# GLA chunk products rewritten: per-head partition slices for the scores, and one inter-chunk product against a block-diagonal state held in persistent tiles

A Trainium2 kernel in Tile, reviewed for correctness before it was run.

## The reference

~~~python
import math
import jax, jax.numpy as jnp
from jax import lax
import numpy as np
D_MODEL = 1024
BATCH = 1
SEQ = 1024
DEPTH = 2
MEM_LEN = 256
EPS = 1e-6
GLA_HEADS = 4
GLA_DV = 96
GLA_DK = 48
GLA_QK = GLA_HEADS * GLA_DK
GLA_WIDTH = GLA_HEADS * GLA_DV
GLA_GATE_RANK = 16
GLA_TAU = 16.0
GLA_CHUNK = 64
CONV_WIDTH = 256
CONV_K = 3
MLA_HEADS = 6
MLA_NOPE = 64
MLA_ROPE = 32
MLA_V = 64
MLA_Q_RANK = 256
MLA_KV_RANK = 256
MLA_WIDTH = MLA_HEADS * MLA_V
ROPE_BASE = 10000.0
Q_BLOCK = 128
D_MIX = GLA_WIDTH + CONV_WIDTH + MLA_WIDTH
MEM_HEADS = 4
MEM_HEAD_DIM = 128
MEM_INNER = MEM_HEADS * MEM_HEAD_DIM
IN_SPLITS = (GLA_QK, GLA_QK, GLA_WIDTH, GLA_GATE_RANK, GLA_WIDTH,
             CONV_WIDTH, CONV_WIDTH, CONV_WIDTH, CONV_WIDTH,
             MLA_Q_RANK, MLA_KV_RANK, MLA_ROPE, MLA_WIDTH)
IN_WIDTH = sum(IN_SPLITS)
kernel_name = 'hybrid_gla_shortconv_mla_memory_trunk'
def _split_points():
    pts, acc = [], 0
    for s in IN_SPLITS[:-1]:
        acc += s
        pts.append(acc)
    return pts
def rms_norm(x, g):
    xf = x.astype(jnp.float32)
    y = xf * lax.rsqrt(jnp.mean(xf * xf, axis=-1, keepdims=True) + EPS)
    return (y * g.astype(jnp.float32)).astype(x.dtype)
def rope_tables(positions):
    inv_freq = 1.0 / (ROPE_BASE ** (jnp.arange(0, MLA_ROPE, 2, dtype=jnp.float32) / MLA_ROPE))
    ang = positions.astype(jnp.float32)[..., None] * inv_freq
    return jnp.cos(ang), jnp.sin(ang)
def apply_rope(x, cos, sin):
    half = MLA_ROPE // 2
    xf = x.astype(jnp.float32)
    x1, x2 = xf[..., :half], xf[..., half:]
    c, s = cos[:, :, None, :], sin[:, :, None, :]
    return jnp.concatenate([x1 * c - x2 * s, x2 * c + x1 * s], axis=-1).astype(x.dtype)
def gla_chunked(q, k, v, log_a):
    B, S, H, dk = q.shape
    dv = v.shape[-1]
    C = GLA_CHUNK
    N = S // C
    def chunks(t):
        return t.astype(jnp.float32).reshape(B, N, C, H, t.shape[-1]).transpose(0, 3, 1, 2, 4)
    qf = chunks(q) * (dk ** -0.5)
    kf, vf, la = chunks(k), chunks(v), chunks(log_a)
    b = jnp.cumsum(la, axis=3)
    b_last = b[:, :, :, -1:, :]
    q_dec = qf * jnp.exp(b)
    k_inv = kf * jnp.exp(-b)
    k_end = kf * jnp.exp(b_last - b)
    mask = jnp.tril(jnp.ones((C, C), dtype=bool))
    A = jnp.einsum('bhncd,bhnjd->bhncj', q_dec, k_inv)
    A = jnp.where(mask, A, 0.0)
    o_intra = jnp.einsum('bhncj,bhnjv->bhncv', A, vf)
    U = jnp.einsum('bhncd,bhncv->bhndv', k_end, vf)
    decay = jnp.exp(b_last[:, :, :, 0, :])
    def step(state, inp):
        u, d = inp
        return d[..., None] * state + u, state
    init = jnp.zeros((B, H, dk, dv), jnp.float32)
    _, s_prev = lax.scan(step, init, (U.transpose(2, 0, 1, 3, 4), decay.transpose(2, 0, 1, 3)))
    s_prev = s_prev.transpose(1, 2, 0, 3, 4)
    o_inter = jnp.einsum('bhncd,bhndv->bhncv', q_dec, s_prev)
    o = o_intra + o_inter
    return o.transpose(0, 2, 3, 1, 4).reshape(B, S, H, dv)
def causal_attention_blocks(q, k, v, scale):
    B, S, H, D = q.shape
    Dv = v.shape[-1]
    nb = S // Q_BLOCK
    qb = q.reshape(B, nb, Q_BLOCK, H, D).transpose(1, 0, 2, 3, 4)
    key_pos = jnp.arange(S)
    def one_block(args):
        qblk, start = args
        s = jnp.einsum('bqhd,bkhd->bhqk', qblk, k).astype(jnp.float32) * scale
        qpos = start + jnp.arange(Q_BLOCK)
        allowed = key_pos[None, :] <= qpos[:, None]
        s = jnp.where(allowed, s, -1e30)
        p = jax.nn.softmax(s, axis=-1).astype(v.dtype)
        return jnp.einsum('bhqk,bkhd->bqhd', p, v)
    out = lax.map(one_block, (qb, jnp.arange(nb) * Q_BLOCK))
    return out.transpose(1, 0, 2, 3, 4).reshape(B, S, H, Dv)
def hybrid_mixer(xn, cos, sin, w_in, gla_w_gate, gla_b_gate, gla_norm, conv_w,
                 mla_q_norm, mla_w_uq, mla_kv_norm, mla_w_ukv, w_out):
    B, S, _ = xn.shape
    proj = xn @ w_in
    (gq, gk, gv, glr, ggate, cc, cb, ch, cgate,
     cq, ckv, kr, mgate) = jnp.split(proj, _split_points(), axis=-1)
    z = glr @ gla_w_gate + gla_b_gate
    log_a = (jax.nn.log_sigmoid(z.astype(jnp.float32)) / GLA_TAU).reshape(B, S, GLA_HEADS, GLA_DK)
    o_gla = gla_chunked(gq.reshape(B, S, GLA_HEADS, GLA_DK),
                        gk.reshape(B, S, GLA_HEADS, GLA_DK),
                        gv.reshape(B, S, GLA_HEADS, GLA_DV), log_a)
    o_gla = rms_norm(o_gla, gla_norm).astype(xn.dtype).reshape(B, S, GLA_WIDTH)
    o_gla = o_gla * jax.nn.silu(ggate)
    u = cc * ch
    conv = lax.conv_general_dilated(u, conv_w[:, None, :].astype(u.dtype), window_strides=(1,),
                                    padding=[(CONV_K - 1, 0)],
                                    dimension_numbers=('NWC', 'WIO', 'NWC'),
                                    feature_group_count=CONV_WIDTH)
    o_conv = cb * conv * jax.nn.silu(cgate)
    qh = (rms_norm(cq, mla_q_norm) @ mla_w_uq).reshape(B, S, MLA_HEADS, MLA_NOPE + MLA_ROPE)
    q_full = jnp.concatenate([qh[..., :MLA_NOPE], apply_rope(qh[..., MLA_NOPE:], cos, sin)], axis=-1)
    kvh = (rms_norm(ckv, mla_kv_norm) @ mla_w_ukv).reshape(B, S, MLA_HEADS, MLA_NOPE + MLA_V)
    k_rope = apply_rope(kr.reshape(B, S, 1, MLA_ROPE), cos, sin)
    k_full = jnp.concatenate([kvh[..., :MLA_NOPE],
                              jnp.broadcast_to(k_rope, (B, S, MLA_HEADS, MLA_ROPE))], axis=-1)
    v_mla = kvh[..., MLA_NOPE:]
    o_mla = causal_attention_blocks(q_full, k_full, v_mla, 1.0 / math.sqrt(MLA_NOPE + MLA_ROPE))
    o_mla = o_mla.reshape(B, S, MLA_WIDTH) * jax.nn.silu(mgate)
    return jnp.concatenate([o_gla, o_conv, o_mla], axis=-1) @ w_out
def memory_cross_attention(hn, mem, norm_mem, wq, wk, wv, wo):
    B, S, _ = hn.shape
    M = mem.shape[1]
    memn = rms_norm(mem, norm_mem)
    q = (hn @ wq).reshape(B, S, MEM_HEADS, MEM_HEAD_DIM)
    k = (memn @ wk).reshape(B, M, MEM_HEADS, MEM_HEAD_DIM)
    v = (memn @ wv).reshape(B, M, MEM_HEADS, MEM_HEAD_DIM)
    s = jnp.einsum('bshd,bmhd->bhsm', q, k).astype(jnp.float32) / math.sqrt(MEM_HEAD_DIM)
    p = jax.nn.softmax(s, axis=-1).astype(v.dtype)
    o = jnp.einsum('bhsm,bmhd->bshd', p, v).reshape(B, S, MEM_INNER)
    return o @ wo
def setup_inputs(seed: int = 0) -> dict:
    key = jax.random.key(seed)
    ks = jax.random.split(key, 24)
    f32 = jnp.float32
    def dense(k, fan_in, fan_out):
        return jax.random.normal(k, (DEPTH, fan_in, fan_out), f32) * (fan_in ** -0.5)
    def gain(k, n):
        return 1.0 + 0.02 * jax.random.normal(k, (DEPTH, n), f32)
    x = jax.random.normal(ks[0], (BATCH, SEQ, D_MODEL), f32)
    mem = jax.random.normal(ks[1], (BATCH, MEM_LEN, D_MODEL), f32)
    offset = jax.random.randint(ks[2], (BATCH, 1), 0, 1024, dtype=jnp.int32)
    positions = jnp.arange(SEQ, dtype=jnp.int32)[None, :] + offset
    return {
        'x': x,
        'mem': mem,
        'positions': positions,
        'norm_mix': gain(ks[3], D_MODEL),
        'w_in': dense(ks[4], D_MODEL, IN_WIDTH),
        'gla_w_gate': dense(ks[5], GLA_GATE_RANK, GLA_QK),
        'gla_b_gate': 0.02 * jax.random.normal(ks[6], (DEPTH, GLA_QK), f32),
        'gla_norm': gain(ks[7], GLA_DV),
        'conv_w': jax.random.normal(ks[8], (DEPTH, CONV_K, CONV_WIDTH), f32) * (CONV_K ** -0.5),
        'mla_q_norm': gain(ks[9], MLA_Q_RANK),
        'mla_w_uq': dense(ks[10], MLA_Q_RANK, MLA_HEADS * (MLA_NOPE + MLA_ROPE)),
        'mla_kv_norm': gain(ks[11], MLA_KV_RANK),
        'mla_w_ukv': dense(ks[12], MLA_KV_RANK, MLA_HEADS * (MLA_NOPE + MLA_V)),
        'w_out': dense(ks[13], D_MIX, D_MODEL),
        'norm_xattn': gain(ks[14], D_MODEL),
        'norm_mem': gain(ks[15], D_MODEL),
        'mem_wq': dense(ks[16], D_MODEL, MEM_INNER),
        'mem_wk': dense(ks[17], D_MODEL, MEM_INNER),
        'mem_wv': dense(ks[18], D_MODEL, MEM_INNER),
        'mem_wo': dense(ks[19], MEM_INNER, D_MODEL),
        'norm_final': 1.0 + 0.02 * jax.random.normal(ks[20], (D_MODEL,), f32),
    }
def reference(x, mem, positions, norm_mix, w_in, gla_w_gate, gla_b_gate, gla_norm, conv_w,
              mla_q_norm, mla_w_uq, mla_kv_norm, mla_w_ukv, w_out, norm_xattn, norm_mem,
              mem_wq, mem_wk, mem_wv, mem_wo, norm_final):
    cos, sin = rope_tables(positions)
    h = x
    for l in range(DEPTH):
        h = h + hybrid_mixer(rms_norm(h, norm_mix[l]), cos, sin, w_in[l], gla_w_gate[l],
                             gla_b_gate[l], gla_norm[l], conv_w[l], mla_q_norm[l], mla_w_uq[l],
                             mla_kv_norm[l], mla_w_ukv[l], w_out[l])
        h = h + memory_cross_attention(rms_norm(h, norm_xattn[l]), mem, norm_mem[l],
                                       mem_wq[l], mem_wk[l], mem_wv[l], mem_wo[l])
    return rms_norm(h, norm_final)
_drawn_inputs = setup_inputs
def setup_inputs(seed=0):
    import zlib
    import numpy as np
    out = dict(_drawn_inputs(seed))
    spreads = {}
    factors = {'gla_b_gate': 8.0,
     'gla_norm': 5.538,
     'mla_q_norm': 8.0,
     'mla_kv_norm': 8.0,
     'norm_xattn': 8.0,
     'norm_mem': 8.0,
     'norm_final': 2.95}
    for name, (base, spread) in spreads.items():
        noise = np.random.default_rng([zlib.crc32(name.encode()), seed]).standard_normal(out[name].shape)
        drawn = base * np.exp(spread * noise) if base else spread * noise
        out[name] = __import__('jax').numpy.asarray(drawn.astype(out[name].dtype))
    for name, factor in factors.items():
        out[name] = (out[name] * factor).astype(out[name].dtype)
    return out
~~~

## The kernel before

This version passed the check below.

Parts that the change does not touch are left out, as marked.

~~~python
import math
from contextlib import ExitStack, nullcontext
import numpy as np
import concourse.bass as bass
import concourse.tile as tile
from concourse import mybir
from concourse._compat import with_exitstack
F32 = mybir.dt.float32
F32R = mybir.dt.float32r
I32 = mybir.dt.int32
U32 = mybir.dt.uint32
AF = mybir.ActivationFunctionType
ALU = mybir.AluOpType
AX = mybir.AxisListType
P = 128
D = 1024
S = 1024
NT = S // P
KT = D // P
DEPTH = 2
MEM = 256
EPS = 1e-6
DK = 48
DV = 96
CH = 64
TAU = 16.0
HEADS = 6
MHEADS = 4
SCALE = 1.0 / math.sqrt(96)
XSCALE = 1.0 / math.sqrt(128)
NWIN = 25
NEG = -1e30
def weave(*gens):
    live = [[g, n, 0.0] for g, n in gens]
    while live:
        for item in list(live):
            item[2] += item[1]
            while item[2] >= 1.0:
                item[2] -= 1.0
                try:
                    next(item[0])
                except StopIteration:
                    live.remove(item)
                    break
def chain(*gens):
    for g in gens:
        yield from g
def run(g):
    for _ in g:
        pass
BUFS = {"s": 60, "p": 9, "pt": 4, "tq": 1, "gt": 4}
BANKS = {"mm": 1, "S": 4, "t": 2, "v": 1}
PAIR = {
    "q1": ("t", "mm"), "k1": ("v", "S"), "gv": ("S", "v"), "gg": ("S", "v"), "mg": ("mm", "t"),
    "conv0": ("mm", "S"), "conv1": ("S", "t"), "lat0": ("mm", "S"), "lat1": ("v", "t"),
    "op": ("S", "t"), "xo": ("t", "S"), "xq0": ("S", "S"), "xq": ("mm", "S"), "mk": ("mm", "t"),
    "mv": ("mm", "S"), "fin": ("v", "t"),
}
ON_VECTOR = {
    "win": (3,), "acc": (0, 2), "conv": (0, 2), "gla": (1, 3), "q": (0,), "mla": (0, 2),
    "wk": (0, 2), "wv": (0, 2), "wq": (0, 2),
}
class Trunk:
    def __init__(self, ctx, tc, A, depth=DEPTH, dbg=None):
        self.tc = tc
        self.nc = tc.nc
        self.A = A
        self.depth = depth
        self.dbg = dbg or {}
        self.cp = ctx.enter_context(tc.tile_pool(name="cp", bufs=1))
        self.sp = ctx.enter_context(tc.tile_pool(name="sp", bufs=1))
        self.wp = ctx.enter_context(tc.tile_pool(name="wp", bufs=1))
        self.mp = ctx.enter_context(tc.tile_pool(name="mp", bufs=1))
        self.dp = ctx.enter_context(tc.tile_pool(name="dp", bufs=1, space=bass.MemoryType.DRAM))
        self.pp = ctx.enter_context(tc.tile_pool(name="pp", bufs=1, space=bass.MemoryType.PSUM))
    def g(self, name, dtype=F32, tag="s", shape=None):
        return self.sp.tile(shape or [P, 512], dtype, tag=tag, bufs=BUFS[tag], name=name)
    def g2(self, name, dtype=F32, tag="s"):
        return [self.g(f"{name}_{c}", dtype, tag) for c in range(2)]
    def parts(self, name):
        return self.g2(name + "_h", F32R), self.g2(name + "_l", F32R)
    def psum(self, tag, name, shape=None):
        return self.pp.tile(shape or [P, 512], F32, tag=tag, bufs=BANKS[tag], name=name)
    def small(self, name, n=4):
        return self.mp.tile([P, n], F32, tag="small", bufs=16, name=name)
    def wraw(self, ap, shape, name):
        raw = self.wp.tile(shape, F32, tag="wr", bufs=2, name=name + "_r")
        self.nc.sync.dma_start(raw, ap)
        return raw
    def wsplit(self, raw, shape, name, eng=None, pin=False):
        hi = self.wp.tile(shape, F32R, tag="w", bufs=6, name=name + "_h")
        lo = self.wp.tile(shape, F32R, tag="w", bufs=6, name=name + "_l")
        ins = self.nc.scalar.copy(hi, raw)
        if pin:
            self.tc.keep_in_program_order(ins)
        n = shape[1]
        step = max(1, n // 2)
        for a in range(0, n, step):
            b = slice(a, a + step)
            self.sub(eng or self.nc.gpsimd, lo[:, b], raw[:, b], hi[:, b])
        return hi, lo
    def wload(self, ap, shape, name, eng=None):
# ... lines 103 to 106 left out
    def pick(self, what, n):
        return self.nc.vector if n % 4 in ON_VECTOR[what] else self.nc.gpsimd
    def sub(self, eng, lo, src, hi):
        return eng.tensor_tensor(lo, src, hi.bitcast(F32), op=ALU.subtract)
    def mul(self, eng, out, a, b):
        eng.tensor_tensor(out, a, b, op=ALU.mult)
    def split(self, hi, lo, src, g=None, eng=None):
        nc = self.nc
        eng = eng or nc.vector
        if g is None:
            nc.scalar.copy(hi, src)
            self.sub(eng, lo, src, hi)
        else:
            nc.scalar.activation(hi, src, AF.Copy, scale=g)
            nc.vector.scalar_tensor_tensor(lo, src, g, hi.bitcast(F32), op0=ALU.mult, op1=ALU.subtract)
    def setup(self):
        self.apart = False
        nc, A, cp = self.nc, self.A, self.cp
        nc.scalar.preload_act_table_set("natural_log_exp_and_others")
        one = self.g("one", tag="pt", shape=[P, P])
        nc.vector.memset(one, 1.0)
        self.ones = cp.tile([P, P], F32R, name="ones")
        nc.vector.tensor_copy(self.ones, one)
        self.eps = cp.tile([P, 1], F32, name="eps")
        nc.vector.memset(self.eps, EPS)
        self.gains = cp.tile([P, A["gains"].shape[1]], F32, name="gains")
        nc.sync.dma_start(self.gains, A["gains"])
        self.ngbias = cp.tile([P, 2 * DEPTH], F32, name="ngbias")
    def setup2(self):
        nc, A, cp = self.nc, self.A, self.cp
        self.ident = cp.tile([P, P], F32, name="ident")
        nc.sync.dma_start(self.ident, A["c_ident"])
        self.tri = cp.tile([P, P], F32, name="tri")
        nc.sync.dma_start(self.tri, A["c_tri"])
        self.gmask = cp.tile([P, P], F32, name="gmask")
        nc.sync.dma_start(self.gmask, A["c_gmask"])
        cm = self.g("cmaskr", tag="pt", shape=[P, 256])
        nc.sync.dma_start(cm, A["c_cmask"])
        self.cmask = cp.tile([P, 256], mybir.dt.bfloat16, name="cmask")
        nc.vector.tensor_copy(self.cmask, cm)
        dup = self.g("dupr", tag="pt", shape=[P, P])
        nc.sync.dma_start(dup, A["c_dup"])
        self.dup = cp.tile([P, P], F32R, name="dup")
        nc.vector.tensor_copy(self.dup, dup)
        for l in range(self.depth):
            o = GOFF[(l, "gbias")]
            nc.vector.tensor_scalar(self.ngbias[:, 2 * l : 2 * l + 2], self.gains[:, o : o + 2], -1.0, None, op0=ALU.mult)
        self.atb = []
        for i in range(2):
            a = cp.tile([P, 2 * P], F32, name=f"atb{i}")
            nc.gpsimd.memset(a, 0.0)
            self.atb.append(a)
        self.atn = 0
    def gain(self, l, what, i=0):
        off = GOFF[(l, what)] + i
        return self.gains[:, off : off + 1]
    def rope_args(self):
        nc, A, cp = self.nc, self.A, self.cp
        self.te = cp.tile([P, S], F32, name="te")
        self.to = cp.tile([P, S], F32, name="to")
        posi = self.g("posi", I32, "p")
        for c in range(2):
            nc.sync.dma_start(
                posi[64 * c : 64 * c + 64], A["positions"][:, c * 512 : c * 512 + 512].broadcast_to([64, 512])
            )
        e = nc.vector
        ang = self.g("ang", tag="p")
        nc.vector.tensor_copy(ang, posi)
        o = GOFF["rope"]
        invf, ca, cb, cc = (self.gains[:, o + i : o + i + 1] for i in range(4))
        e.tensor_scalar(ang, ang, invf, 1.0, op0=ALU.mult, op1=ALU.mult)
        n = self.g("ropen", tag="p")
        magic = 1.5 * 2.0**23
        for inv, pieces in RED:
            e.tensor_scalar(n, ang, inv, magic, op0=ALU.mult, op1=ALU.add)
            e.tensor_scalar(n, n, -magic, 1.0, op0=ALU.add, op1=ALU.mult)
            for c in pieces:
                e.scalar_tensor_tensor(ang, n, -c, ang, op0=ALU.mult, op1=ALU.add)
        nc.scalar.activation(n, ang, AF.Abs)
        e.tensor_scalar(ang, ang, cb, cc, op0=ALU.mult, op1=ALU.add)
        e.scalar_tensor_tensor(ang, n, ca, ang, op0=ALU.mult, op1=ALU.add)
        pi = float(np.float32(math.pi))
        if pi > math.pi:
            pi = float(np.nextafter(np.float32(pi), np.float32(0)))
        e.tensor_scalar(ang, ang, pi, -pi, op0=ALU.min, op1=ALU.max)
        e.memset(self.te[0:64], 1.0)
        e.memset(self.to[64:128], 1.0)
        self.ang = ang
    def rope_tables(self):
        nc = self.nc
        for c in range(2):
            cs = slice(c * 512, c * 512 + 512)
            src = self.ang[64 * c : 64 * c + 64]
            nc.scalar.activation(self.te[64:128, cs], src, AF.Sin)
            nc.scalar.activation(self.to[0:64, cs], src, AF.Sin)
        ins = nc.scalar.preload_act_table_set("natural_log_exp_and_others")
        self.tc.keep_in_program_order(ins)
    def rstd_half(self, acc, out, n, name, scale=None, tag="mm", behind=None):
        nc = self.nc
        hi, lo = self.norm_parts(acc, name)
        with self.tc.issue_after(behind) if behind is not None else nullcontext():
            self.norm_sums(hi, lo, out, n, name, scale, tag)
    def norm_parts(self, acc, name):
        hi, lo = self.g(f"{name}_ah", F32R, "pt"), self.g(f"{name}_al", F32R, "pt")
        self.split(hi, lo, acc)
        return hi, lo
    def norm_sums(self, hi, lo, out, n, name, scale, tag, pin=False):
        nc = self.nc
        ps = self.psum(tag, f"{name}_ms")
        for i, part in enumerate((hi, lo)):
            ins = nc.tensor.matmul(ps, self.ones, part, start=i == 0, stop=i == 1)
            if pin:
                self.pin(ins)
        nc.scalar.activation(out, ps, AF.Ln, scale=1.0 / n, bias=self.eps)
        nc.scalar.activation(out, out, AF.Exp, scale=-0.5)
        if scale is not None:
            nc.vector.tensor_scalar(out, out, scale, None, op0=ALU.mult)
    def begin_stream(self, l, what):
        self.xn = []
        self.acc = None
        self.norm_of = (l, what)
    def absorb(self, m, ht, c, name, src=None, acc_eng=None, tag="pt"):
        nc = self.nc
        l, what = self.norm_of
        if c == 0:
            self.xn.append(([None, None], [None, None]))
            if m == 0:
                self.acc = self.g2(f"{name}_acc", tag="p")
        for i, n in enumerate("hl"):
            self.xn[m][i][c] = self.g(f"{name}_x{m}_{n}{c}", F32R)
        xh, xl = self.xn[m]
        s = ht if src is None else src
        self.split(xh[c], xl[c], s, self.gain(l, what, m))
        if m == 0:
            nc.scalar.activation(self.acc[c], s, AF.Square)
        else:
# ... lines 243 to 246 left out
            )
        nc.sync.dma_start(self.hd[m][c], ht)
    def mm3(self, ps, a, b, first, last, **k):
        nc = self.nc
        nc.tensor.matmul(ps, a[0], b[0], start=first, stop=False, **k)
        nc.tensor.matmul(ps, a[0], b[1], start=False, stop=False, **k)
        self.last_mm = nc.tensor.matmul(ps, a[1], b[0], start=False, stop=last, **k).ins
    def proj(self, ps, w, xs, c):
        n = len(xs)
# ... lines 256 to 258 left out
    def prelude(self):
        nc, A = self.nc, self.A
        self.hd = [[self.dp.tile([P, 512], F32, name=f"hd{m}_{c}") for c in range(2)] for m in range(KT)]
# ... lines 262 to 285 left out
        self.wfirst = [
            [self.wp.tile([P, KT, P], F32R, tag="w", bufs=6, name=f"win0_{i}_{n}") for n in "hl"] for i in range(3)
        ]
        def split_w(f, i):
            hi, lo = (t[:, 4 * f : 4 * f + 4] for t in self.wfirst[i])
            self.pin(nc.scalar.copy(hi, raws[i, f]))
            self.pin(self.sub(nc.vector, lo, raws[i, f], hi))
        self.split_w = split_w
    def pin(self, ins):
        return self.tc.keep_in_program_order(ins)
    def first_products(self):
        nc = self.nc
        self.gq[0], self.gk[0], self.vf[0] = (self.g2(n) for n in ("gq0_0", "gk0_0", "vf0_0"))
        dst = (self.gq[0], self.gk[0], self.vf[0])
        tags = (("S", "S"), ("S", "S"), ("mm", "v"))
        names = ("gq0_0", "gk0_0", "gv0_0")
        pss = [[None, None] for _ in range(3)]
        self.begin_stream(0, "mix")
        self.acc = self.g2("h0_acc", tag="p")
        self.x1 = self.xn = [self.parts(f"h0_x{m}") for m in range(KT)]
        self.R = self.acc
        def parts(m, c):
            hi, lo = (t[c] for t in self.xn[m])
            src, gain = self.xr[m, c], self.gain(0, "mix", m)
            self.pin(nc.scalar.activation(hi, src, AF.Copy, scale=gain))
            self.pin(nc.vector.scalar_tensor_tensor(
                lo, src, gain, hi.bitcast(F32), op0=ALU.mult, op1=ALU.subtract
            ))
        def square(m, c):
# ... lines 315 to 318 left out
        def product(i, c, *ks):
            for k in ks:
# ... lines 321 to 324 left out
                for n, (u, v) in enumerate(((0, 0), (0, 1), (1, 0))):
                    self.last_mm = self.pin(nc.tensor.matmul(
                        pss[i][c], a[u], b[v], start=k + n == 0, stop=(k, n) == (KT - 1, 2)
                    )).ins
        def evict(c):
            for i in range(3):
                self.pin(nc.vector.tensor_tensor(dst[i][c], pss[i][c], self.R[c], op=ALU.mult))
        parts(0, 0)
        self.split_w(0, 0)
# ... lines 334 to 363 left out
        for k in range(5):
            square(k, 1)
            product(0, 1, k)
            product(1, 1, k)
        self.norm_sums(nh, nl, self.R[0], D, "n1_0_0", None, "t", pin=True)
        for k in range(5, KT):
            square(k, 1)
# ... lines 371 to 374 left out
        product(2, 1, *range(KT))
        q1 = self.in_q(0, 1, PAIR["q1"])
        self.apart = True
        with self.tc.issue_after(self.last_mm):
            next(q1)
        self.apart = False
        self.norm_sums(nh, nl, self.R[1], D, "n1_0_1", None, "t", pin=True)
        evict(1)
        run(q1)
    def mem_prelude(self):
        nc, A = self.nc, self.A
        self.memd = [self.dp.tile([P, 2, MEM], F32, name=f"memd{g}") for g in range(4)]
        ms = []
        for t in range(2):
            s = self.g2(f"mem{t}")
            r = self.small(f"memr{t}", 2)
            for f in range(2):
                nc.sync.dma_start(s[f], A["mem"][t * P : (t + 1) * P, f * 512 : f * 512 + 512])
                sq = self.g(f"memsq{t}_{f}", tag="pt")
                nc.scalar.activation(sq, s[f], AF.Square, accum_out=r[:, f : f + 1])
            nc.vector.tensor_tensor(r[:, 0:1], r[:, 0:1], r[:, 1:2], op=ALU.add)
            nc.scalar.activation(r[:, 0:1], r[:, 0:1], AF.Ln, scale=1.0 / D, bias=self.eps)
            nc.scalar.activation(r[:, 0:1], r[:, 0:1], AF.Exp, scale=-0.5)
            for f in range(2):
                nc.vector.tensor_scalar(s[f], s[f], r[:, 0:1], None, op0=ALU.mult)
            ms.append(s)
            yield
        for g in range(4):
            ps = self.psum("t", f"memt_{g}")
            for j in range(2):
                k = 2 * g + j
                for t in range(2):
                    nc.tensor.transpose(
                        ps[:, j * MEM + t * P : j * MEM + (t + 1) * P],
                        ms[t][k // 4][:, (k % 4) * P : (k % 4 + 1) * P], self.ident,
                    )
            mt = self.g(f"memT{g}", tag="pt")
            nc.vector.tensor_copy(mt, ps)
            nc.sync.dma_start(self.memd[g].rearrange("p k c -> p (k c)"), mt)
            yield
    def win(self, l, i, name, dst, tags=("mm", "S")):
        w = self.wtile(self.A["w_in"][l, i], f"win{l}_{i}", eng=self.pick("win", i))
        for c in range(2):
            ps = self.psum(tags[c], f"{name}_ps{c}")
            self.proj(ps, w, self.x1, c)
            if self.apart:
                yield
            self.last_evict = self.nc.vector.tensor_tensor(dst(c), ps, self.R[c], op=ALU.mult).ins
            yield
    def silu(self, g, name):
        nc = self.nc
        tmp = self.g(name, tag="gt")
        nc.scalar.activation(tmp, g, AF.Abs)
        nc.scalar.activation(tmp, tmp, AF.Exp, scale=-1.0)
        nc.scalar.activation(tmp, tmp, AF.Ln, bias=1.0)
        nc.vector.scalar_tensor_tensor(tmp, g, 0.0, tmp, op0=ALU.min, op1=ALU.subtract)
        nc.scalar.activation(tmp, tmp, AF.Exp)
        self.mul(nc.gpsimd, g, g, tmp)
    def gate(self, l, i, dram, name):
        gs = []
        def dst(c):
            gs.append(self.g(f"{name}_{c}", tag="gt"))
            return gs[-1]
        n = 0
        for _ in self.win(l, i, name, dst, PAIR[name[:2]]):
            self.silu(gs[n], f"{name}s_{n}")
            self.nc.sync.dma_start(dram[n], gs[n])
            n += 1
            yield
    def in_q(self, l, p, tags=("mm", "S")):
        self.gq[p] = self.g2(f"gq{l}_{p}")
        yield from self.win(l, 5 * p, f"gq{l}_{p}", lambda c: self.gq[p][c], tags)
    def in_k(self, l, p, tags=("mm", "S")):
        self.gk[p] = self.g2(f"gk{l}_{p}")
        yield from self.win(l, 5 * p + 1, f"gk{l}_{p}", lambda c: self.gk[p][c], tags)
    def in_v(self, l, f, tags=("mm", "S")):
        self.vf[f] = self.g2(f"vf{l}_{f}")
        yield from self.win(l, 2 + f, f"gv{l}_{f}", lambda c: self.vf[f][c], tags)
    def v_tokens(self, l):
        nc = self.nc
        for t in range(NT):
            ps = self.psum("t", f"gvt{l}_{t}")
            for f in range(3):
                nc.tensor.transpose(
                    ps[:, f * P : (f + 1) * P], self.vf[f][t // 4][:, (t % 4) * P : (t % 4 + 1) * P], self.ident
                )
            self.gv[t] = self.g(f"gv{l}_{t}", shape=[P, 384])
            nc.scalar.copy(self.gv[t], ps[:, :384])
            if t % 2 == 1:
                yield
    def gla_front(self, l, p):
        nc = self.nc
        bias = self.gain(l, "gbias", p)
        tot = self.mp.tile([P, 2 * NT], F32, tag="tot", bufs=2, name=f"tot{l}_{p}")
        dec = self.mp.tile([P, NT], F32, tag="dec", bufs=2, name=f"dec{l}_{p}")
        self.dec[p] = dec
        q0 = self.gq[p]
        q1 = self.g2(f"gq1_{l}_{p}")
        for c in range(2):
            a = self.g(f"gla_a{l}_{p}_{c}", tag="p")
            b = self.g(f"gla_b{l}_{p}_{c}", tag="p")
            ps = self.psum("t", f"z{l}_{p}_{c}")
            nc.tensor.matmul(ps, self.wg[:, p, :], self.glr[c][0:80], start=True, stop=True)
            nc.scalar.activation(a, ps, AF.Abs, bias=bias)
            nc.scalar.activation(b, ps, AF.Relu, bias=self.ngbias[:, 2 * l + p : 2 * l + p + 1], scale=-1.0)
            nc.scalar.activation(a, a, AF.Exp, scale=-1.0)
            nc.scalar.activation(a, a, AF.Ln, bias=1.0)
            nc.gpsimd.tensor_tensor(b, b, a, op=ALU.add)
            for j in (0, 256):
                js = slice(j, j + 256)
                nc.vector.tensor_tensor_scan(a[:, js], self.cmask, b[:, js], 0.0, op0=ALU.mult, op1=ALU.add)
            tc8 = tot[:, 8 * c : 8 * c + 8]
            nc.vector.tensor_copy(tc8, a.rearrange("p (n c) -> p n c", c=CH)[:, :, CH - 1])
            first = a.rearrange("p (t n c) -> p t n c", n=2, c=CH)[:, :, 0]
            nc.vector.tensor_tensor(
                first, first, tc8.rearrange("p (t n) -> p t n", n=2)[:, :, 0:1].broadcast_to([P, 4, CH]),
                op=ALU.subtract,
            )
            yield
            nc.scalar.activation(b, a, AF.Exp, scale=-1.0 / TAU)
            nc.scalar.activation(a, a, AF.Exp, scale=1.0 / TAU)
            nc.vector.scalar_tensor_tensor(q0[c], q0[c], self.gain(l, "gqs", p), b, op0=ALU.mult, op1=ALU.mult)
            nc.scalar.copy(q1[c][64:128], q0[c][64:128])
            nc.gpsimd.memset(q1[c][0:64], 0.0)
            nc.gpsimd.memset(q0[c][64:128], 0.0)
            self.mul(nc.gpsimd, self.gk[p][c], self.gk[p][c], a)
            yield
        n = NT - 1
        ends = tot[:, 1 : 2 * n + 1].rearrange("p (t n) -> p t n", n=2)[:, :, 0]
        starts = tot[:, 2 : 2 * n + 2].rearrange("p (t n) -> p t n", n=2)[:, :, 0]
        nc.vector.tensor_tensor(dec[:, 0:n], ends, starts, op=ALU.add)
        nc.scalar.activation(dec[:, 0:n], dec[:, 0:n], AF.Exp, scale=-1.0 / TAU)
        self.gq[p] = (q0, q1)
    def gla_start(self, l):
        nc = self.nc
        self.dec = [None, None]
        raw = self.g(f"wgr{l}", tag="pt", shape=[80, 2, P])
        nc.sync.dma_start(raw, self.A["w_gate"][l])
        self.wg = self.g(f"wg{l}", F32R, shape=[80, 2, P])
        nc.scalar.copy(self.wg, raw)
        self.sub(nc.vector, self.wg[64:80], raw[64:80], self.wg[64:80])
        self.glr = self.g2(f"glr{l}", F32R)
        for c in range(2):
            z, q = self.glr[c], self.gq[0][c]
            nc.scalar.copy(z[0:80], q[0:80])
            self.sub(nc.vector, z[32:48], q[0:16], z[0:16])
            nc.scalar.copy(z[64:80], q[0:16])
        self.kr = self.g2(f"kr{l}")
        for c in range(2):
            for dst, (q, r) in enumerate(((0, 64), (1, 0), (1, 0), (0, 64))):
                nc.sync.dma_start(self.kr[c][dst * 16 : dst * 16 + 16], self.gq[q][c][r : r + 16])
    def gla_body(self, l, p):
        nc = self.nc
        q, k, dec = self.gq[p], self.gk[p], self.dec[p]
        Q = None
        st = None
        for t in range(NT):
            c = t // 4
            ts = slice((t % 4) * P, (t % 4 + 1) * P)
            if t % 4 == 0:
                ps = self.psum("t", f"kTps{l}_{p}_{t}")
                for j in range(4):
                    nc.tensor.transpose(ps[:, j * P : (j + 1) * P], k[c][:, j * P : (j + 1) * P], self.ident)
                kT = self.g(f"kT{l}_{p}_{t}", shape=[P, 4, P])
                nc.scalar.copy(kT, ps.rearrange("p (j c) -> p j c", j=4))
            gv = self.gv[t]
            pair = slice(2 * p * DV, 2 * (p + 1) * DV)
            at = self.psum("S", f"at{l}_{p}_{t}")
            for h in range(2):
                nc.tensor.matmul(at[:, h * P : (h + 1) * P], k[c][:, ts], q[h][c][:, ts], start=True, stop=True)
            ab = self.atb[self.atn % 2]
            self.atn += 1
            nc.vector.copy_predicated(
                ab.rearrange("p (h c) -> p h c", h=2),
                self.gmask.bitcast(U32).rearrange("p (o c) -> p o c", o=1).broadcast_to([P, 2, P]),
                at[:, : 2 * P].rearrange("p (h c) -> p h c", h=2),
            )
            if t % 2 == 0:
                osb = self.g(f"osb{l}_{p}_{t}", tag="p", shape=[P, 2, 192])
            o = self.psum("v", f"o{l}_{p}_{t}")
            for h in range(2):
                oc = slice(h * DV, (h + 1) * DV)
                nc.tensor.matmul(
                    o[:, oc], ab[:, h * P : (h + 1) * P], gv[:, (2 * p + h) * DV : (2 * p + h + 1) * DV],
                    start=True, stop=st is None, skip_group_check=True,
                )
                if st is not None:
                    nc.tensor.matmul(
                        o[:, oc], q[h][c][:, ts], st[:, oc], start=False, stop=True, skip_group_check=True,
                    )
            if t < NT - 1:
                u = self.psum("S", f"up{l}_{p}_{t}")
                nc.tensor.matmul(u[:, 0:192], kT[:, t % 4, :], gv[:, pair], start=True, stop=True)
                if Q is None:
                    Q = self.mp.tile([P, 192], F32, tag="Q", bufs=2, name=f"Q{l}_{p}")
                    nc.vector.tensor_copy(Q, u[:, 0:192])
                else:
                    nc.vector.scalar_tensor_tensor(
                        Q, Q, dec[:, t - 1 : t], u[:, 0:192], op0=ALU.mult, op1=ALU.add
                    )
                st = self.mp.tile([P, 192], F32, tag="st", bufs=3, name=f"st{l}_{p}_{t}")
                nc.scalar.activation(st, Q, AF.Copy, scale=dec[:, t : t + 1])
            nc.scalar.copy(osb[:, t % 2, :], o[:, 0:192])
            if t % 2 == 1:
                sq = self.g(f"osq{l}_{p}_{t}", tag="p", shape=[P, 2, 192])
                self.mul(nc.gpsimd, sq, osb, osb)
                ms = self.small(f"oms{l}_{p}_{t}", 4)
                nc.vector.tensor_reduce(ms, sq.rearrange("p t (h d) -> p (t h) d", d=DV), axis=AX.X, op=ALU.add)
                nc.scalar.activation(ms, ms, AF.Ln, scale=1.0 / DV, bias=self.eps)
                nc.scalar.activation(ms, ms, AF.Exp, scale=-0.5)
                for j in range(2):
                    tt = t - 1 + j
                    ov = self.gv[tt][:, 192 * p : 192 * p + 192]
                    nc.vector.tensor_tensor(
                        ov.rearrange("p (h d) -> p h d", d=DV), osb[:, j].rearrange("p (h d) -> p h d", d=DV),
                        ms[:, 2 * j : 2 * j + 2].rearrange("p (a o) -> p a o", o=1).broadcast_to([P, 2, DV]),
                        op=ALU.mult,
                    )
                    nc.sync.dma_start(self.god[tt][:, 192 * p : 192 * p + 192], ov)
                yield
    def gla_mix(self, l):
        nc = self.nc
        for j in range(2):
            hi, lo = self.parts(f"mix{l}_{3 + j}")
            for c in range(2):
                self.split(hi[c], lo[c], self.cy[j][c], eng=self.pick("conv", 2 * j + c))
            self.mix[3 + j] = (hi, lo)
            yield
        for c in range(2):
            go = []
            for j in range(4):
                go.append(self.g(f"go{l}_{c}_{j}", shape=[P, 384]))
                nc.sync.dma_start(go[j], self.god[4 * c + j])
            for f in range(3):
                if c == 0:
                    self.mix[f] = self.parts(f"mix{l}_{f}")
                hi, lo = self.mix[f]
                gt = self.g(f"ggl{l}_{f}_{c}", tag="p")
                nc.sync.dma_start(gt, self.ggd[f][c])
                ps = self.psum("t", f"gmps{l}_{f}_{c}")
                for j in range(4):
                    nc.tensor.transpose(ps[:, j * P : (j + 1) * P], go[j][:, f * P : (f + 1) * P], self.ident)
                nc.vector.scalar_tensor_tensor(gt, ps, self.gain(l, "gnorm", f), gt, op0=ALU.mult, op1=ALU.mult)
                self.split(hi[c], lo[c], gt, eng=self.pick("gla", f + c))
                yield
    def conv(self, l, j):
        nc = self.nc
        base = 10 + 4 * j
        tags = PAIR[f"conv{j}"]
        u = self.g2(f"cc{l}_{j}")
        y = self.g2(f"cy{l}_{j}")
        self.cy[j] = y
        yield from self.win(l, base, f"cc{l}_{j}", lambda c: u[c], tags)
        tmp = {}
        def dst(name):
            def f(c):
                tmp[c] = self.g(f"{name}{l}_{j}_{c}", tag="pt")
                return tmp[c]
            return f
        w = [self.gain(l, "conv", 2 * k + j) for k in range(3)]
        c = 0
        for _ in self.win(l, base + 1, f"ch{l}_{j}", dst("ch"), tags):
            self.mul(nc.gpsimd, u[c], u[c], tmp[c])
            nc.scalar.activation(y[c], u[c], AF.Copy, scale=w[2])
            for s in (1, 2):
                nc.vector.scalar_tensor_tensor(
                    y[c][:, s:], u[c][:, : 512 - s], w[2 - s], y[c][:, s:], op0=ALU.mult, op1=ALU.add
                )
                if c == 1:
                    nc.vector.scalar_tensor_tensor(
                        y[1][:, :s], u[0][:, 512 - s :], w[2 - s], y[1][:, :s], op0=ALU.mult, op1=ALU.add
                    )
            c += 1
            yield
        c = 0
        for _ in self.win(l, base + 3, f"cg{l}_{j}", dst("cg"), tags):
            self.silu(tmp[c], f"cgs{l}_{j}_{c}")
            self.mul(nc.gpsimd, y[c], y[c], tmp[c])
            c += 1
            yield
        c = 0
        for _ in self.win(l, base + 2, f"cb{l}_{j}", dst("cb"), tags):
            self.mul(nc.gpsimd, y[c], y[c], tmp[c])
            c += 1
            yield
    def latent(self, l, what, base):
        nc = self.nc
        raw = [self.g2(f"{what}{l}_{i}") for i in range(2)]
        acc = self.g2(f"{what}acc{l}", tag="pt")
        for i in range(2):
            c = 0
            for _ in self.win(l, base + i, f"{what}{l}_{i}", lambda c: raw[i][c], PAIR[f"lat{i}"]):
                if i == 0:
                    nc.scalar.activation(acc[c], raw[i][c], AF.Square)
                else:
                    sq = self.g(f"{what}sq{l}_{c}", tag="pt")
                    nc.scalar.activation(sq, raw[i][c], AF.Square)
                    nc.vector.tensor_tensor(acc[c], acc[c], sq, op=ALU.add)
# ... lines 673 to 676 left out
        for c in range(2):
            self.rstd_half(acc[c], acc[c], 256, f"{what}{l}_{c}", tag="S")
            for i in range(2):
                hi, lo = parts[i]
                nc.vector.tensor_tensor(raw[i][c], raw[i][c], acc[c], op=ALU.mult)
                self.split(hi[c], lo[c], raw[i][c], self.gain(l, what, i))
        yield
    def krope(self, l):
        nc = self.nc
        for c in range(2):
            kr = self.kr[c]
            cs = slice(c * 512, c * 512 + 512)
            nc.vector.tensor_tensor(kr[0:64], kr[0:64], self.to[0:64, cs], op=ALU.mult)
            ps = self.psum("t", f"yps{l}_{c}")
            parts = self.g(f"krp{l}_{c}", F32R, "pt")
            nc.scalar.copy(parts[0:64], kr[0:64])
            self.sub(nc.vector, parts[64:128], kr[0:64], parts[0:64])
            nc.tensor.matmul(ps, self.dup, parts, start=True, stop=True)
            yh = self.g(f"yh{l}_{c}", F32R, "pt")
            yl = self.g(f"yl{l}_{c}", F32R, "pt")
            nc.scalar.activation(yh, ps, AF.Copy, scale=SCALE)
            nc.vector.scalar_tensor_tensor(yl, ps, SCALE, yh.bitcast(F32), op0=ALU.mult, op1=ALU.subtract)
            for i, t in enumerate((yh, yl)):
                nc.sync.dma_start(self.yd[i][c], t.bitcast(F32))
# ... lines 701 to 706 left out
    def mla_v(self, l):
# ... lines 708 to 710 left out
        for t in range(NT):
            ts = slice((t % 4) * P, (t % 4 + 1) * P)
            ps = self.psum(("mm", "v", "S")[t % 3], f"Vps{l}_{t}")
            for k in range(2):
                a = tuple(x[t // 4][:, ts] for x in self.ckv[k])
                self.mm3(ps[:, :384], a, wv(k, 0, 384), k == 0, k == 1)
            self.V.append(self.g(f"V{l}_{t}", shape=[P, 384]))
            nc.scalar.copy(self.V[t], ps[:, :384])
            yield
    def mla_k(self, l, p):
        nc = self.nc
        ks = [self.parts(f"k{l}_{2 * p + h}") for h in range(2)]
        for c in range(2):
            ps = self.psum("v" if p else "S", f"kps{l}_{p}_{c}")
            self.proj(ps, lambda k: self.wkn(k, p * P, (p + 1) * P), self.ckv, c)
            for h in range(2):
                hs = slice(64 * h, 64 * h + 64)
                kh, kl = ks[h]
                nc.scalar.activation(kh[c][hs], ps[hs], AF.Copy, scale=SCALE)
                nc.vector.scalar_tensor_tensor(
                    kl[c][hs], ps[hs], SCALE, kh[c][hs].bitcast(F32), op0=ALU.mult, op1=ALU.subtract
                )
                ys = slice(64 - 64 * h, 128 - 64 * h)
                for i in range(2):
                    nc.sync.dma_start(ks[h][i][c][ys].bitcast(F32), self.yd[i][c][ys])
            yield
        self.kp[2 * p], self.kp[2 * p + 1] = ks
    def mla_q(self, l, h):
# ... lines 739 to 746 left out
        for c in range(2):
            cs = slice(c * 512, c * 512 + 512)
            ps = self.psum("v" if c and h in (3, 5) else "S", f"qps{l}_{h}_{c}")
            self.proj(ps, lambda k: w(k, j * P, (j + 1) * P), self.cq, c)
# ... lines 751 to 791 left out
    def mla_tail(self, l, h, ip):
# ... lines 793 to 831 left out
        if hh == 0:
            self.tq = self.mp.tile([P, 256], F32, tag="avt", bufs=2, name=f"avt{l}_{p}_{ip}")
# ... lines 834 to 1094 left out
    def dram(self, name, n, shape):
        return [self.dp.tile(shape, F32, name=f"{name}{i}") for i in range(n)]
# ... lines 1097 to 1203 left out
@with_exitstack
def tile_trunk(ctx: ExitStack, tc: tile.TileContext, A, out, depth=DEPTH, dbg=None):
    Trunk(ctx, tc, A, depth, dbg).go(out)
def _gain_layout():
# ... lines 1208 to 1218 left out
GOFF, NGAIN = _gain_layout()
# ... lines 1220 to 1236 left out
RED = _reduction()
# ... lines 1238 to 1367 left out
def kernel(**inputs):
# ... lines 1369 to 1372 left out
    for name, v in layout(inputs).items():
        arrays[f"in_{name}"] = v
        A[name] = nc.dram_tensor(f"in_{name}", v.shape, mybir.dt.from_np(v.dtype), kind="ExternalInput").ap()
    out = nc.dram_tensor("out_0", (S, D), F32, kind="ExternalOutput").ap()
# ... lines 1377 to 1381 left out
~~~

## The change

The change removes the zero-padded second copy of the GLA queries. Scores for each head of a pair now contract only that head's 64 partitions, and the carried state is kept block-diagonal in four persistent, pre-zeroed tiles. One matmul over all 192 columns can then add the inter-chunk term for both heads. This saves copies, memsets and matmuls, and it frees the `gq1` slots, so the `s` tag shrinks from 60 to 59.

~~~diff
--- before.py
+++ after.py
@@ -47,9 +47,9 @@
         yield from g
 def run(g):
     for _ in g:
         pass
-BUFS = {"s": 60, "p": 9, "pt": 4, "tq": 1, "gt": 4}
+BUFS = {"s": 59, "p": 9, "pt": 4, "tq": 1, "gt": 4}
 BANKS = {"mm": 1, "S": 4, "t": 2, "v": 1}
 PAIR = {
     "q1": ("t", "mm"), "k1": ("v", "S"), "gv": ("S", "v"), "gg": ("S", "v"), "mg": ("mm", "t"),
     "conv0": ("mm", "S"), "conv1": ("S", "t"), "lat0": ("mm", "S"), "lat1": ("v", "t"),
@@ -156,8 +156,12 @@
             a = cp.tile([P, 2 * P], F32, name=f"atb{i}")
             nc.gpsimd.memset(a, 0.0)
             self.atb.append(a)
         self.atn = 0
+        self.stb = [[cp.tile([P, 2 * DV], F32, name=f"stb{p}_{i}") for i in range(2)] for p in range(2)]
+        for pair in self.stb:
+            for a in pair:
+                nc.gpsimd.memset(a, 0.0)
     def gain(self, l, what, i=0):
         off = GOFF[(l, what)] + i
         return self.gains[:, off : off + 1]
     def rope_args(self):
@@ -467,10 +471,9 @@
         bias = self.gain(l, "gbias", p)
         tot = self.mp.tile([P, 2 * NT], F32, tag="tot", bufs=2, name=f"tot{l}_{p}")
         dec = self.mp.tile([P, NT], F32, tag="dec", bufs=2, name=f"dec{l}_{p}")
         self.dec[p] = dec
-        q0 = self.gq[p]
-        q1 = self.g2(f"gq1_{l}_{p}")
+        q = self.gq[p]
         for c in range(2):
             a = self.g(f"gla_a{l}_{p}_{c}", tag="p")
             b = self.g(f"gla_b{l}_{p}_{c}", tag="p")
             ps = self.psum("t", f"z{l}_{p}_{c}")
@@ -492,20 +495,16 @@
             )
             yield
             nc.scalar.activation(b, a, AF.Exp, scale=-1.0 / TAU)
             nc.scalar.activation(a, a, AF.Exp, scale=1.0 / TAU)
-            nc.vector.scalar_tensor_tensor(q0[c], q0[c], self.gain(l, "gqs", p), b, op0=ALU.mult, op1=ALU.mult)
-            nc.scalar.copy(q1[c][64:128], q0[c][64:128])
-            nc.gpsimd.memset(q1[c][0:64], 0.0)
-            nc.gpsimd.memset(q0[c][64:128], 0.0)
+            nc.vector.scalar_tensor_tensor(q[c], q[c], self.gain(l, "gqs", p), b, op0=ALU.mult, op1=ALU.mult)
             self.mul(nc.gpsimd, self.gk[p][c], self.gk[p][c], a)
             yield
         n = NT - 1
         ends = tot[:, 1 : 2 * n + 1].rearrange("p (t n) -> p t n", n=2)[:, :, 0]
         starts = tot[:, 2 : 2 * n + 2].rearrange("p (t n) -> p t n", n=2)[:, :, 0]
         nc.vector.tensor_tensor(dec[:, 0:n], ends, starts, op=ALU.add)
         nc.scalar.activation(dec[:, 0:n], dec[:, 0:n], AF.Exp, scale=-1.0 / TAU)
-        self.gq[p] = (q0, q1)
     def gla_start(self, l):
         nc = self.nc
         self.dec = [None, None]
         raw = self.g(f"wgr{l}", tag="pt", shape=[80, 2, P])
@@ -540,9 +539,10 @@
             gv = self.gv[t]
             pair = slice(2 * p * DV, 2 * (p + 1) * DV)
             at = self.psum("S", f"at{l}_{p}_{t}")
             for h in range(2):
-                nc.tensor.matmul(at[:, h * P : (h + 1) * P], k[c][:, ts], q[h][c][:, ts], start=True, stop=True)
+                hs = slice(64 * h, 64 * h + 64)
+                nc.tensor.matmul(at[:, h * P : (h + 1) * P], k[c][hs, ts], q[c][hs, ts], start=True, stop=True)
             ab = self.atb[self.atn % 2]
             self.atn += 1
             nc.vector.copy_predicated(
                 ab.rearrange("p (h c) -> p h c", h=2),
@@ -557,12 +557,10 @@
                 nc.tensor.matmul(
                     o[:, oc], ab[:, h * P : (h + 1) * P], gv[:, (2 * p + h) * DV : (2 * p + h + 1) * DV],
                     start=True, stop=st is None, skip_group_check=True,
                 )
-                if st is not None:
-                    nc.tensor.matmul(
-                        o[:, oc], q[h][c][:, ts], st[:, oc], start=False, stop=True, skip_group_check=True,
-                    )
+            if st is not None:
+                nc.tensor.matmul(o[:, 0:192], q[c][:, ts], st, start=False, stop=True, skip_group_check=True)
             if t < NT - 1:
                 u = self.psum("S", f"up{l}_{p}_{t}")
                 nc.tensor.matmul(u[:, 0:192], kT[:, t % 4, :], gv[:, pair], start=True, stop=True)
                 if Q is None:
@@ -571,10 +569,12 @@
                 else:
                     nc.vector.scalar_tensor_tensor(
                         Q, Q, dec[:, t - 1 : t], u[:, 0:192], op0=ALU.mult, op1=ALU.add
                     )
-                st = self.mp.tile([P, 192], F32, tag="st", bufs=3, name=f"st{l}_{p}_{t}")
-                nc.scalar.activation(st, Q, AF.Copy, scale=dec[:, t : t + 1])
+                st = self.stb[p][t % 2]
+                for h in range(2):
+                    hs, hd = slice(64 * h, 64 * h + 64), slice(h * DV, (h + 1) * DV)
+                    nc.scalar.activation(st[hs, hd], Q[hs, hd], AF.Copy, scale=dec[hs, t : t + 1])
             nc.scalar.copy(osb[:, t % 2, :], o[:, 0:192])
             if t % 2 == 1:
                 sq = self.g(f"osq{l}_{p}_{t}", tag="p", shape=[P, 2, 192])
                 self.mul(nc.gpsimd, sq, osb, osb)
~~~

## The check

The check is the build for the chip, then a run in the instruction-level simulator with its race detector on. The run must end, and the outputs must be finite and agree with the reference within bounds. The ways it can end:

A. it passes
B. a data race: two accesses to the same memory (SBUF, PSUM or DRAM) that nothing orders, a PSUM bank conflict among them
C. a semaphore race: a wait that different increments can meet, or an increment or clear that is not ordered with a wait and can change what the wait sees
D. deadlock or hang: instructions wait on each other for ever, whether the build finds the cycle, the simulator stops, or the run times out
E. NaN or inf turns up in an output or on the way
F. wrong values: finite, but they differ from the reference by more than the check allows
G. a read of memory that was never written or still holds another tile's data, or an access out of bounds
H. the build refuses the kernel: no space, an operand or instruction that the hardware rules do not allow, or a check of the builder such as low-precision accumulation
I. the chip stops the program with an error

## The review, before the run

**Accumulation in `o` (least trusted).** `o` is a single PSUM bank (tag `v`, one buffer). The old order per head was intra with `start=True`, then inter with `start=False`, and only then the next head. The second head's start came after the first head's sum was complete.

The new order for t ≥ 1 is:
1. h=0 intra, `start=True`, columns 0:96. Bits 0:96 are set.
2. h=1 intra, `start=True`, columns 96:192. By the Trainium skill's PSUM page, a first-matmul flag clears the written bits of the whole 2 KiB bank on the quadrants written, not just its own columns. The output covers all 128 partitions, so bits 0:96 are now clear and bits 96:192 are set.
3. `nc.tensor.matmul(o[:, 0:192], q[c][:, ts], st, start=False, ...)`. Columns 96:192 accumulate. Columns 0:96 find clear bits and are overwritten.

The first head of each pair (heads 0 and 2) therefore keeps only `q @ st` and loses its `ab @ gv` term for t = 1..7. At t = 0, `st is None`, so nothing follows and the data of both heads survives. `skip_group_check=True` removes the check that might have objected to two open groups. PE order is fixed, so no timing hides this.

The lost term holds each token's own chunk, its own key included. The row is then RMS-normalised, multiplied by the gain and gated, so the error is of the order of the signal in half the GLA heads over 7/8 of the sequence, in both layers. The values stay finite, since `eps` guards the Ln. No tolerance suited to a kernel that splits operands into hi/lo parts would admit it.

**Scores in `at`.** Two `start=True` matmuls go to disjoint columns and nothing accumulates afterwards, so the cleared bits do no harm. The operands now start at partitions 0 and 64 with K=64, which are legal row positions and match between `k[c][hs, ts]` and `q[c][hs, ts]`. They are different row tiles writing one bank with no wait between them. The skill's PSUM page reports such concurrent writes as a collision on silicon. Whether the simulator models this is uncertain, so some chance goes to B.

**Block-diagonal algebra.** `Q` holds all four 64×96 blocks. The two ACT copies write only `st[hs, hd]`, with `dec[hs, t : t + 1]` on the same partitions. Off-diagonal blocks keep the zeros from `nc.gpsimd.memset(a, 0.0)` and are never written again. An unmasked `q` against this state gives the same inter term as the old masked `q`.

**Extra rows in `gq`.** Rows 0:16 and 64:80 carry gate and rope inputs (`gla_start`). The previous version also left such rows in the contraction for the head that owned them. Nothing new enters.

**Reuse of `stb[p][t % 2]`.** Trip t writes it, trip t+1 reads it, and trip t+2 overwrites it. Tile sees these accesses and orders ACT behind PE. Layer 1 starts again with t=0 and does not read the state before writing it. Uninitialised reads are closed by the memsets.

**Types and indexing.** `self.gq[p]` stays a list over c, and `gla_body` now uses `q[c]`. The old tuple assignment is gone, so the two agree.

**Space.** Four `stb` tiles cost 4×768 = 3072 bytes per partition. Dropping `st` returns 3×768 = 2304 and one `s` slot returns 2048, for a net saving of 1280 bytes.

**Slots.** Up to four `gq1` tiles no longer exist, against one slot removed. A peak of exactly 60 outside GLA, in code not shown, could deadlock the build. That cannot be fully closed.

**Semaphores.** All are generated by Tile; none is touched by hand.

Chances: A 10%, B 7%, C 1%, D 5%, E 1%, F 70%, G 2%, H 3%, I 1%.

Forecast: F

## The result

The version failed with a data race.

~~~text
PsumBankConflict: PSUM bank conflict (core 0): PE WRITE(at0_0_0_1113) and the earlier PE WRITE(at0_0_0_1113) both use PSUM bank 1, partitions 0-31, and nothing orders them: the earlier instruction is PE instruction #445 and engine PE is only synchronized with PE instructions through #423. PSUM collision: two Tensor Engine matmuls from different row tiles (stationary operands at SBUF partitions 0 and 64, tiling mode 64x128) write the same PSUM bank quadrant (partitions 0-127 and 0-127) without ordering. The PE array runs different row tiles of one tiling mode concurrently; on trn2 this is NRT error 1004 (PSUM_COLLISION) at 4 or more fp32 columns per matmul and silently wrong sums at 1-2 columns. Order the two with a semaphore wait, or put them on different banks. (neuron-cc's scheduler fences such pairs, in a pass concourse does not run; Tile serializes the accesses to each PSUM bank.)
Prior Instruction I-1114 :  PE Matmult out=[dt.float32@at0_0_0_1113_set:[[512, 128], [1, 128]]] in=[dt.float32@gq0_0_0_200_set:[[512, 64], [1, 128]], dt.float32@gk0_0_0_202_set:[[512, 64], [1, 128]]] start_tensor_calc=True stop_tensor_calc=True tile_size=(64, 128) tile_position=(0, 0) 
Current Instruction I-1115 :  PE Matmult out=[dt.float32@at0_0_0_1113_set+128:[[512, 128], [1, 128]]] in=[dt.float32@gq0_0_0_200_set+32768:[[512, 64], [1, 128]], dt.float32@gk0_0_0_202_set+32768:[[512, 64], [1, 128]]] start_tensor_calc=True stop_tensor_calc=True tile_size=(64, 128) tile_position=(64, 0)  update:S[PE_49]+=2
~~~

## The repair

A later version passed the same check. Against the failing version:

~~~diff
--- before.py
+++ after.py
@@ -532,37 +532,35 @@
             ts = slice((t % 4) * P, (t % 4 + 1) * P)
             if t % 4 == 0:
                 ps = self.psum("t", f"kTps{l}_{p}_{t}")
                 for j in range(4):
                     nc.tensor.transpose(ps[:, j * P : (j + 1) * P], k[c][:, j * P : (j + 1) * P], self.ident)
                 kT = self.g(f"kT{l}_{p}_{t}", shape=[P, 4, P])
                 nc.scalar.copy(kT, ps.rearrange("p (j c) -> p j c", j=4))
             gv = self.gv[t]
             pair = slice(2 * p * DV, 2 * (p + 1) * DV)
-            at = self.psum("S", f"at{l}_{p}_{t}")
+            ats = []
             for h in range(2):
                 hs = slice(64 * h, 64 * h + 64)
-                nc.tensor.matmul(at[:, h * P : (h + 1) * P], k[c][hs, ts], q[c][hs, ts], start=True, stop=True)
+                ats.append(self.psum("S", f"at{l}_{p}_{t}_{h}"))
+                nc.tensor.matmul(ats[h][:, 0:P], k[c][hs, ts], q[c][hs, ts], start=True, stop=True)
             ab = self.atb[self.atn % 2]
             self.atn += 1
-            nc.vector.copy_predicated(
-                ab.rearrange("p (h c) -> p h c", h=2),
-                self.gmask.bitcast(U32).rearrange("p (o c) -> p o c", o=1).broadcast_to([P, 2, P]),
-                at[:, : 2 * P].rearrange("p (h c) -> p h c", h=2),
-            )
+            for h in range(2):
+                nc.vector.copy_predicated(ab[:, h * P : (h + 1) * P], self.gmask.bitcast(U32), ats[h][:, 0:P])
             if t % 2 == 0:
                 osb = self.g(f"osb{l}_{p}_{t}", tag="p", shape=[P, 2, 192])
             o = self.psum("v", f"o{l}_{p}_{t}")
             for h in range(2):
                 oc = slice(h * DV, (h + 1) * DV)
                 nc.tensor.matmul(
                     o[:, oc], ab[:, h * P : (h + 1) * P], gv[:, (2 * p + h) * DV : (2 * p + h + 1) * DV],
-                    start=True, stop=st is None, skip_group_check=True,
+                    start=h == 0, stop=st is None, skip_group_check=True,
                 )
             if st is not None:
                 nc.tensor.matmul(o[:, 0:192], q[c][:, ts], st, start=False, stop=True, skip_group_check=True)
             if t < NT - 1:
                 u = self.psum("S", f"up{l}_{p}_{t}")
                 nc.tensor.matmul(u[:, 0:192], kT[:, t % 4, :], gv[:, pair], start=True, stop=True)
                 if Q is None:
                     Q = self.mp.tile([P, 192], F32, tag="Q", bufs=2, name=f"Q{l}_{p}")
                     nc.vector.tensor_copy(Q, u[:, 0:192])
~~~

## Which parts matter

Each of these was run through the same check:

- only the part of the repair at lines 541 to 551 (from `at = self.psum("S", f"at{l}_{p}_{t}")`) of the failing version: gave wrong values ("output 0 (1, 1024, 1024): relative error 1.112e+00 (under 2e-2 is asked for); farthest at (0, 307, 179): 8.515535354614258 for -10.49777603149414")
- only the part of the repair at lines 559 to 559 (from `start=True, stop=st is None, skip_group_check=True,`) of the failing version: failed with a data race, as before

## Why

**The race.** The failing line is the score product in `gla_body`:

`nc.tensor.matmul(at[:, h * P : (h + 1) * P], k[c][hs, ts], q[c][hs, ts], start=True, stop=True)`

`hs = slice(64 * h, 64 * h + 64)` cuts the contraction in half. Head 0 takes partitions 0 to 63 of `k` and `q`, and head 1 takes 64 to 127. The tool shows the second operands at `+32768`, which is 64 rows of 512 elements. It prints `tile_position=(0, 0)` for I-1114 and `tile_position=(64, 0)` for I-1115, both with `tile_size=(64, 128)`.

These are two row tiles of one tiling mode, and the array runs such tiles concurrently. Both write the single tile `at0_0_0`, which is layer 0, pair 0, trip t = 0. Columns 0:128 and 128:256 are disjoint, but each output covers all 128 partitions of bank 1. A conflict is judged by bank and quadrant, so disjoint columns do not help.

No wait lies between the two. The earlier write is PE instruction #445, and PE is synchronised only through #423. In the old code both products contracted all 128 partitions, with the other head's rows zeroed in `q0` or `q1`. They were not separate row tiles, and the check passed.

**A second, independent fault.** The `o` products of the two heads both carry `start=True` before the merged inter-chunk matmul. Head 1's start clears the written bits of the whole bank, so the inter product overwrites columns 0:96 instead of adding to them. For t = 1 to 7 the first head of each pair loses its intra-chunk term. The race stopped the run before any output was compared, so this fault did not show.

**What the repair does.** Run alone, the part at lines 541 to 551 moves the result from a race to "relative error 1.112e+00 (under 2e-2 is asked for)". It therefore removes the race. It gives each head its own PSUM tile through `ats.append(self.psum("S", f"at{l}_{p}_{t}_{h}"))`. Tag `S` has four one-bank buffers, so the concurrent writes land in different banks, which is a remedy the message itself lists. This cures the collision rather than silencing the check. Splitting `copy_predicated` in two follows from having two source tiles.

Run alone, the part at line 559 still fails with the same race, so it has no bearing on it. With both parts the check passes, so `start=h == 0` cures the wrong values. Head 0's start clears the bank, head 1 finds its own columns clear and overwrites them, and the inter product then accumulates over all 192 columns.

**Not settled.** The message says "Tile serializes the accesses to each PSUM bank", yet no wait came between these two products. The evidence does not show why. Keeping one bank and adding a semaphore wait, the message's other remedy, was not run. The same lines execute for every trip, pair and layer, but only the first conflict was reported.

## On a chip

Yes. The Trainium skill's page "PSUM — Partial Sum Buffer" reports that two matmul writes from different row tiles into one bank and quadrant raise error 1004 at four or more fp32 columns, and each product here writes 128. By the same page the masked `o` fault would also harm a chip, as silently wrong sums with no error.

## The review in hindsight

The review found the pair that failed. It wrote that the score products "are different row tiles writing one bank with no wait between them" and that such writes are a collision on silicon. It then set the point aside with "Whether the simulator models this is uncertain, so some chance goes to B", and gave B 7%.

What went unchecked was the stated check itself: the run has a race detector on, and letter B includes a PSUM bank conflict. A collision documented for the chip and unguarded in the code deserved more than a remainder. The numbers were in the code: contraction slices 0:64 and 64:128, 128 output columns each, one `at` tile, all four quadrants.

The review named "Accumulation in `o`" as the least trusted place and forecast F. That fault is real, since the run with only the first part of the repair gave wrong values. It comes second, because the race stops the run before outputs are compared. The step missing was to ask which of two faults is met first.

## What to carry to other kernels

When a matmul's contraction is cut to a slice of 32 or 64 partitions, it can become a row tile, and row tiles at different positions can run concurrently. Check that the outputs of such row tiles of one tiling mode go to different PSUM banks or quadrants, or that a wait or an explicit drain lies between them; disjoint columns of one bank and quadrant are not enough. When several products write different columns of the same bank and quadrants and a later one accumulates across all of those columns, check that no product after the first carries `start=True`. When two faults are found, ask which the check meets first: a race is reported before any value is compared.
